# A change to a kernel

A Trainium2 kernel in raw Bass. Each change is traced through the code before it is run; then its result is given, and at the end why.

## The inputs

From the reference program:

~~~python
D_MODEL = 1024
BATCH = 1
SEQ = 1024
DEPTH = 1
DEC_BATCH = 8
DEC_SEQ = 8
PAST_LEN = 2048
PAGE_SIZE = 128
MIX_WIDTH = D_MODEL
DA_WIDTH = MIX_WIDTH // 2
DA_HEAD_DIM = 64
DA_HEADS = DA_WIDTH // (2 * DA_HEAD_DIM)
HG_WIDTH = MIX_WIDTH - DA_WIDTH
HG_EXPAND = 128
HG_HEADS = HG_WIDTH // HG_EXPAND
HG_DV = HG_WIDTH // HG_HEADS
HG_CHUNK = 64
Q_BLOCK = 128
N_GROUPS = 4
EXPERTS_PER_GROUP = 4
N_EXPERTS = N_GROUPS * EXPERTS_PER_GROUP
TOP_K_INNER = 2
EXPERT_FF = D_MODEL // 4
IN_COLS = 3 * DA_WIDTH + 4 * HG_WIDTH
EPS = 1e-6
NEG_INF = -1e30
kernel_name = "hymba_diffattn_hgrn2_hiermoe_step"
~~~

The reference program's inputs, by name, type and shape:

~~~text
x_prompt: float32 [1, 1024, 1024]
x_sample: float32 [8, 8, 1024]
cache_k: float32 [1, 160, 128, 4, 128]
cache_v: float32 [1, 160, 128, 4, 128]
state_hgrn: float32 [1, 8, 4, 128, 128]
page_table: int32 [8, 16]
norm1_w: float32 [1, 1024]
w_in: float32 [1, 1024, 3584]
q_norm_w: float32 [1, 64]
k_norm_w: float32 [1, 64]
lambda_q1: float32 [1, 64]
lambda_k1: float32 [1, 64]
lambda_q2: float32 [1, 64]
lambda_k2: float32 [1, 64]
subln_w: float32 [1, 128]
hg_lb: float32 [2, 512]
hg_norm_w: float32 [1, 128]
w_out: float32 [1, 1024, 1024]
norm2_w: float32 [1, 1024]
w_router_grp: float32 [1, 1024, 4]
b_router_grp: float32 [1, 4]
w_router_exp: float32 [1, 1024, 16]
b_router_exp: float32 [1, 16]
w_gate: float32 [1, 16, 1024, 256]
w_up: float32 [1, 16, 1024, 256]
w_down: float32 [1, 16, 256, 1024]
~~~

## The kernel

This version passes the check below. Parts that the changes do not touch are left out, as marked.

~~~python
from contextlib import ExitStack
import concourse.bass as bass
from concourse import mybir
F32 = mybir.dt.float32
F32R = mybir.dt.float32r
I32 = mybir.dt.int32
U8 = mybir.dt.uint8
ALU = mybir.AluOpType
ACT = mybir.ActivationFunctionType
AX = mybir.AxisListType
D = 1024
KD = D // 128
SEQ = 1024
NT = SEQ // 128
DB, DS = 8, 8
NS = DB * DS
TOK = SEQ + NS
TILES = NT + 1
GROUPS = [(0, 384), (384, 384), (768, 320)]
HEADS = 4
# ... lines 21 to 24 left out
NE, NG, EG = 16, 4, 4
# ... lines 26 to 28 left out
UP, DOWN = KD * 2 * FF, FC * D
# ... lines 30 to 42 left out
        self.eng, self.sem, self.n, self.turn, self.per = eng, sem, 0, 0, 0
# ... lines 44 to 54 left out
def rows(t):
    return 128 if t < NT else NS
def cols(t):
    return slice(t * 128, t * 128 + rows(t))
def build(nc, a, out):
    with ExitStack() as ctx:
        m = Named()
        sb = lambda n, s, dt=F32: ctx.enter_context(nc.sbuf_tensor(n, s, dt))
# ... lines 63 to 65 left out
        m.n1w = sb("n1w", [128, KD])
        m.n2w = sb("n2w", [128, KD])
        m.qw = sb("qw", [128, 1])
        m.kw = sb("kw", [128, 1])
        m.subw = sb("subw", [128, 1])
        m.hgw = sb("hgw", [128, 1])
# ... lines 72 to 89 stand in the diff
                norm_phase(nc, a, m)
                proj_phase(nc, a, out, m)
                attention_phase(nc, a, out, m)
            heads_and_decode_phase(nc, a, out, m)
        with ExitStack() as late:
            sb = lambda n, s, dt=F32: late.enter_context(nc.sbuf_tensor(n, s, dt))
# ... lines 96 to 102 left out
            m.expert_in = [late.enter_context(nc.semaphore(f"expert_in{r}")) for r in range(RING)]
            mix_phase(nc, a, m)
            moe_phase(nc, a, out, m)
def scope(nc, ctx):
    sb = lambda n, s, dt=F32: ctx.enter_context(nc.sbuf_tensor(n, s, dt))
    made = []
    def sem(n):
        made.append(ctx.enter_context(nc.semaphore(n)))
        return made[-1]
    sem.made = made
# ... lines 113 to 116 left out
def load_expert(sp, a, m, n):
    e, r = n % NG * EG + n // NG, n % RING
    up = m.ring[:, r * UP:r * UP + UP].rearrange("p (k f) -> p k f", k=KD)
# ... lines 120 to 128 left out
def norm_phase(nc, a, m):
    with ExitStack() as ctx:
        sb, sem = scope(nc, ctx)
# ... lines 132 to 134 left out
        xt = sb("n_xt", [128, 2, KD, 128])
# ... lines 136 to 155 left out
        block = ctx.enter_context(nc.Block())
        xp = a.x_prompt[0, :, :].rearrange("(t p) d -> t p d", p=128)
        SMALL = [(m.n1w[:, :], a.norm1_w[0, :].rearrange("(c p) -> p c", p=128)),
# ... lines 159 to 163 left out
                 (m.subw[:, :], column(a.subln_w[0, :], 128)),
                 (m.hgw[:, :], column(a.hg_norm_w[0, :], 128)),
                 (hb[:, :, :], a.hg_lb.rearrange("l (h p) -> p l h", p=128))]
        SMALL += [(lam[:, n, :], v[0, :].partition_broadcast(128)) for n, v in
                  enumerate((a.lambda_q1, a.lambda_k1, a.lambda_q2, a.lambda_k2))]
        @block.gpsimd
        def _(pool):
# ... lines 171 to 186 left out
            def rest(t, u, n):
                pool.wait_ge(rounded, t + 1)
                tok = bass.ds(t * 128, n)
                pool.tensor_tensor(m.xl[:, :, tok], xt[:, u, :, 0:n], m.xh[:, :, tok], ALU.subtract).then_inc(split, 1)
# ... lines 191 to 193 left out
            rest(NT, 0, NS)
# ... lines 195 to 197 left out
        def _(sp):
            def load(t, u, free):
                if free is not None:
                    sp.wait_ge(xs_ready, free)
                n = 128 if not isinstance(t, int) or t < NT else NS
# ... lines 203 to 206 left out
            with nc.allow_non_contiguous_dma("small weight vectors"):
                for dst, src in SMALL:
                    sp.dma_start(dst, src).then_inc(w_in, 16)
# ... lines 210 to 214 left out
        def _(act):
# ... lines 216 to 236 left out
            scale_tile(NT, 0, NS, NT // 2)
# ... lines 238 to 241 left out
        def _(pe):
# ... lines 243 to 258 left out
            transpose_tile(NT, 0, NS)
        @block.vector
        def _(dve):
# ... lines 262 to 267 left out
            step(dve.tensor_scalar(m.subw[:, :], m.subw[:, :], 1.0 - LAM_INIT, None, ALU.mult))
# ... lines 269 to 271 left out
            for n in range(2):
                step(dve.tensor_tensor(hb[:, n, :], hb[:, n, :], hm[:, :], ALU.subtract))
            step.wait()
            dve.sem_inc(small, 1)
            def evacuate(t, u, n):
# ... lines 277 to 283 left out
                dve.tensor_copy(m.xh[:, :, bass.ds(t * 128, n)], xt[:, u, :, 0:n]).then_inc(rounded, 1)
# ... lines 285 to 287 left out
            evacuate(NT, 0, NS)
            dve.wait_ge(small_exp, 2)
            step(dve.tensor_tensor(prod[:, 0, 0:1], dots[:, 1:2], dots[:, 0:1], ALU.subtract))
            step(dve.tensor_tensor(hs[:, :], hb[:, 0, :], hb[:, 1, :], ALU.add))
            step.wait()
            step(dve.tensor_scalar(m.coef[:, 1:2], prod[:, 0, 0:1], LAM_INIT, None, ALU.subtract))
# ... lines 294 to 299 left out
def proj_phase(nc, a, out, m):
# ... lines 301 to 304 left out
    with ExitStack() as ctx:
        sb, sem = scope(nc, ctx)
        w = sb("p_w", [128, 2, KD, 128])
        wh, wl = sb("p_wh", [128, 2, KD, 128], F32R), sb("p_wl", [128, 2, KD, 128], F32R)
        wv = sb("p_wv", [128, KD, 256])
        wvh, wvl = sb("p_wvh", [128, KD, 256], F32R), sb("p_wvl", [128, KD, 256], F32R)
# ... lines 311 to 317 left out
        v_stored = m.v_stored
# ... lines 319 to 321 left out
        block = ctx.enter_context(nc.Block())
        @block.sync
        def _(sp):
            with sp.Fori(0, HEADS) as t:
                for n in range(NC):
                    sp.wait_ge(w_ready, t * NC + n + 1)
                    sp.sem_inc(sp_gate, 1)
                    sp.dma_start(w[:, n, :, :], w_in_d[:, :, bass.ds(t * 128 + FIRST[n], 128)]).then_inc(w_in[n], 16)
                    if n == 1:
                        sp.wait_ge(wv_ready, t + 1)
                        sp.sem_inc(sp_gate, 1)
                        for j, c in enumerate(FIRST_V):
                            sp.dma_start(wv[:, :, j * 128:j * 128 + 128], w_in_d[:, :, bass.ds(t * 128 + c, 128)]).then_inc(wv_in, 16)
        @block.gpsimd
        def _(pool):
# ... lines 337 to 340 left out
            zi = m.zi[:, 0:SEQ, :].rearrange("h (t p) e -> h p t e", p=128)
            pool.sem_inc(v_left, 1)
            with pool.Fori(0, HEADS) as t:
                pool.wait_ge(v_read, t * TILES + TILES + 2)
                pool.sem_inc(gate, 1)
                pool.dma_start(vp[t, :, :, :], vs[:, 0:NT, 0:128]).then_inc(v_stored, 16)
                pool.dma_start(vsm[t, :, :], vs[0:NS, NT, 0:128]).then_inc(v_stored, 16)
                pool.dma_start(zi[t, :, :, :], vs[:, 0:NT, 128:256]).then_inc(v_stored, 16)
                pool.dma_start(m.zi[t, SEQ:TOK, :], vs[0:NS, NT, 128:256]).then_inc(v_stored, 16)
                pool.wait_ge(v_stored, t * 64 + 64)
                pool.sem_inc(v_left, 1)
        @block.tensor
        def _(pe):
            def project(t, n):
# ... lines 355 to 357 left out
                for k in range(KD):
                    for i, (left, right) in enumerate(((wh, m.xh), (wh, m.xl), (wl, m.xh))):
                        for g, (c0, w0) in enumerate(GROUPS):
                            ins = pe.matmul(m.ps[:, 3 * u + g, 0:w0], left[:, u, k, :], right[:, k, c0:c0 + w0],
                                            start=(k == 0 and i == 0), stop=(k == KD - 1 and i == 2))
                ins.then_inc(z_done, 1)
            def project_v(t, j):
                pe.wait_ge(v_read, t * TILES + j + (2 if j == 0 else 1))
                for k in range(KD):
                    for i, (left, right) in enumerate(((m.xh, wvh), (m.xh, wvl), (m.xl, wvh))):
                        ins = pe.matmul(m.ps[0:rows(j), 6 + j % 2, 0:256], left[:, k, cols(j)], right[:, k, :],
                                        start=(k == 0 and i == 0), stop=(k == KD - 1 and i == 2))
# ... lines 370 to 379 left out
        def _(act):
            def round_w(t, n):
                act.wait_ge(w_in[n], t * 16 + 16)
                act.wait_ge(z_done, t * NC + n + 1)
                act.activation(wh[:, n, :, :], w[:, n, :, :], ACT.Copy).then_inc(w_rounded, 1)
# ... lines 385 to 391 stand in the diff
            with act.Fori(0, HEADS) as t:
                round_w(t, 0)
                round_w(t, 1)
                act.wait_ge(wv_in, t * 32 + 32)
# ... lines 396 to 400 left out
        def _(dve):
            def rest_of_w(t, n):
                dve.wait_ge(w_rounded, t * NC + n + 1)
                dve.tensor_tensor(wl[:, n, :, :], w[:, n, :, :], wh[:, n, :, :], ALU.subtract).then_inc(w_ready, 1)
# ... lines 405 to 407 left out
            with dve.Fori(0, HEADS) as t:
# ... lines 409 to 411 left out
                dve.tensor_tensor(wvl[:, :, :], wv[:, :, :], wvh[:, :, :], ALU.subtract).then_inc(wv_ready, 1)
# ... lines 413 to 416 left out
def attention_phase(nc, a, out, m):
# ... lines 418 to 420 left out
    with ExitStack() as ctx:
        sb, sem = scope(nc, ctx)
        sq, sk, rq, rk, qT, kT = (sb(f"a_{n}", [128, TOK]) for n in ("sq", "sk", "rq", "rk", "qT", "kT"))
        v = sb("a_v", [128, NT, 128])
        kt = sb("a_kt", [128, TILES, 128])
        P = sb("a_P", [128, 2, SEQ])
        A = sb("a_A", [128, SEQ])
        AT = sb("a_AT", [128, SEQ])
        oT = sb("a_oT", [128, SEQ])
        so = sb("a_so", [128, SEQ])
        ro = sb("a_ro", [128, SEQ])
# ... lines 432 to 434 left out
        w = sb("a_w", [128, KD, 128])
        wh, wl = sb("a_wh", [128, 2, KD, 128], F32R), sb("a_wl", [128, 2, KD, 128], F32R)
        zs = sb("a_zs", [128, TOK])
# ... lines 438 to 454 left out
        head_done = sem("a_head_done")
        dve_step = sem("a_dve_step")
        old_sems, m.old_sems = m.old_sems, sem.made
        block = ctx.enter_context(nc.Block())
        flat = m.ps[:, :, :].rearrange("p b n -> p (b n)")
        @block.sync
        def _(sp):
# ... lines 462 to 465 left out
            with sp.Fori(0, HEADS) as h:
                def load_w(n):
                    sp.wait_ge(w_ready, h * NZ + n + 1)
                    sp.sem_inc(sp_gate, 1)
                    sp.dma_start(w[:, :, :], w_in_d[:, :, bass.ds(h * 128 + FIRST[n], 128)]).then_inc(w_in, 16)
# ... lines 471 to 477 left out
                sp.dma_start(ks[h, :, :], kt[0:NS, NT, :]).then_inc(stored, 16)
# ... lines 479 to 481 left out
        def _(pool):
# ... lines 483 to 486 left out
            with pool.Fori(0, HEADS) as h:
                pool.wait_ge(q_ready, h + 1)
                for mm in range(2):
                    o = m.qbd[64 * mm:64 * mm + 64, :, h, 8 * mm:8 * mm + 8]
                    i = qT[64 * mm:64 * mm + 64, SEQ:TOK].rearrange("p (b t) -> p b t", b=DB)
# ... lines 492 to 494 left out
                pool.tensor_copy(m.kS[:, h, :], kT[:, SEQ:TOK]).then_inc(saved, 1)
                pool.wait_ge(saved, h * 3 + 3 + 1)
                for n in range(NZ):
                    pool.wait_ge(z_read, h * UNITS + 3 * n + 3 + 1)
                    pool.sem_inc(pool_gate, 1)
# ... lines 500 to 505 stand in the diff
                for (c0, w0), b in zip(GROUPS, banks):
                    last = pe.matmul(m.ps[:, b, 0:w0], m.halves[:, :], s[:, c0:c0 + w0], start=True, stop=True)
                last.then_inc(meaned[n], 1)
            def prepare(h):
                if not (isinstance(h, int) and h == 0):
                    pe.wait_ge(exp_done, h * 16)
                for n, sn in enumerate((sq, sk)):
                    pe.wait_ge(squared[n], h + 1)
                    mean(n, sn, (3 * n, 3 * n + 1, 3 * n + 2))
            def head(h, prepare_next):
                pe.wait_ge(k_ready, h + 1)
                for t in range(TILES):
                    last = pe.transpose(m.ps[0:rows(t), 3 + t // 4, t % 4 * 128:t % 4 * 128 + 128],
                                        kT[:, cols(t)], m.ident[:, :])
                last.then_inc(kt_done, 1)
                pe.wait_ge(kt_ready, h + 1)
                def project(q):
                    if q == 0:
                        pe.wait_ge(o_read, h + 1)
                    n, (c0, w0) = q // 3, GROUPS[q % 3]
# ... lines 526 to 528 left out
                    for k in range(KD):
                        for j, (left, right) in enumerate(((wh, m.xh), (wh, m.xl), (wl, m.xh))):
                            ins = pe.matmul(m.ps[:, 7, 0:w0], left[:, n % 2, k, :], right[:, k, c0:c0 + w0],
                                            start=(k == 0 and j == 0), stop=(k == KD - 1 and j == 2))
                    ins.then_inc(z_done, 1)
                def score(i):
                    L = (i + 1) * 128
                    for mm in range(2):
                        if i:
                            pe.wait_ge(exp_done, h * 16 + 2 * i - 1 + mm)
                        for c in range(0, L, 512):
                            w0 = min(512, L - c)
                            last = pe.matmul(m.ps[:, 2 * mm + c // 512, 0:w0],
                                             qT[64 * mm:64 * mm + 64, i * 128:i * 128 + 128],
                                             kT[64 * mm:64 * mm + 64, c:c + w0], start=True, stop=True)
# ... lines 544 to 576 left out
        @block.scalar
        def _(act):
            act.sem_inc(o_read, 1)
            act.sem_inc(o_squared, 1)
            act.sem_inc(z_read, 1)
# ... lines 582 to 588 stand in the diff
                    act.wait_ge(meaned[n], h + 1)
                    for (c0, w0), b in zip(GROUPS, banks):
                        last = act.activation(rr[:, c0:c0 + w0], m.ps[:, b, 0:w0], ACT.Ln, bias=m.eps[:, :])
                    last.then_inc(ms_read[n], 1)
                    act.wait_ge(ms_read[n], h + 1)
                    act.activation(rr[:, :], rr[:, :], ACT.Exp, scale=-0.5).then_inc(r_ready[n], 1)
            def head(h, last):
# ... lines 596 to 598 left out
                def read_unit(q):
                    if q % 3 == 0:
                        act.wait_ge(z_left, h * NZ + q // 3 + 1)
                    c0, w0 = GROUPS[q % 3]
                    act.wait_ge(z_done, h * UNITS + q + 1)
                    act.activation(zs[:, c0:c0 + w0], m.ps[:, 7, 0:w0], ACT.Copy).then_inc(z_read, 1)
                def read_o(g):
                    act.wait_ge(av_done, h * NT + 4 * g + 4)
                    act.activation(oT[:, g * 512:g * 512 + 512], m.ps[:, 6, :], ACT.Copy)
                    return act.activation(so[:, g * 512:g * 512 + 512], m.ps[:, 6, :], ACT.Square)
                round_w(0)
                def exps(i):
                    L = (i + 1) * 128
# ... lines 612 to 616 left out
                for i in range(NT):
                    act.wait_ge(at_done, h * NT + i + 1 + 1)
                    L = (i + 1) * 128
# ... lines 620 to 627 left out
                    if i == 3:
                        act.wait_ge(head_done, h + 1)
# ... lines 630 to 637 left out
                for g in range(2):
                    ins = act.activation(ro[:, g * 512:g * 512 + 512], m.ps[:, 6 + g, :], ACT.Ln, bias=m.eps[:, :])
                ins.then_inc(o_read, 1)
                act.wait_ge(o_read, h + 1 + 1)
                act.activation(ro[:, :], ro[:, :], ACT.Exp, scale=-0.5).then_inc(ro_ready, 1)
# ... lines 643 to 646 left out
            head(HEADS - 1, True)
        @block.vector
        def _(dve):
            step = Steps(dve, dve_step)
# ... lines 651 to 657 stand in the diff
                dve.wait_ge(r_ready[1], h + 1)
                dve.scalar_tensor_tensor(kT[:, :], zk, m.kw[:, :], rk[:, :], ALU.mult, ALU.mult).then_inc(k_ready, 1)
            def head(h, prepare_next):
                dve.wait_ge(stored, h * 32 + 1)
# ... lines 662 to 664 left out
                dve.tensor_copy(kt[0:NS, NT, :], m.ps[0:NS, 5, 0:128]).then_inc(kt_ready, 1)
                def maxes(i):
                    L = (i + 1) * 128
# ... lines 668 to 674 left out
                def rest_of_w(n):
                    dve.wait_ge(w_rounded, h * NZ + n + 1)
                    dve.tensor_tensor(wl[:, n % 2, :, :], w[:, :, :], wh[:, n % 2, :, :], ALU.subtract).then_inc(w_ready, 1)
                maxes(0)
                rest_of_w(0)
                for i in range(NT):
                    L = (i + 1) * 128
# ... lines 682 to 690 left out
                                             ALU.mult, ALU.add).then_inc(a_ready, 1)
                    if i + 1 < NT:
                        maxes(i + 1)
                    if i in (1, 3):
# ... lines 695 to 701 stand in the diff
                step.begin(h, 42)
                head(h, lambda: prepare(h + 1))
                step.end(HEADS - 1)
            head(HEADS - 1, lambda: None)
def heads_and_decode_phase(nc, a, out, m):
    W = SEQ // 2
    WS = W + NS
    UT = W // 128
    UNITS = 2 * HEADS
    BLOCK = 32
# ... lines 712 to 718 stand in the diff
        z = {n: sb(f"h_z{n}", [128, WS]) for n in "fqg"}
        si, ti, xi, sh, gt = (sb(f"h_{n}", [128, BLOCK], I32) for n in ("si", "ti", "xi", "sh", "gt"))
        mask = sb("h_mask", [128, BLOCKED, BLOCK], U8)
        diag = sb("h_diag", [128, BLOCK])
        keep = sb("h_keep", [128, WS])
        tiny = sb("h_tiny", [128, 1])
        sn, b, bk, oT, so, q, kk = (sb(f"h_{n}", [128, WS]) for n in ("sn", "b", "bk", "oT", "so", "q", "kk"))
# ... lines 726 to 735 left out
        vblk = sb("h_vblk", [NS, DB, 128])
# ... lines 737 to 752 left out
        K = sb("d_K", [128, KR, PG, 512])
        V = sb("d_V", [128, VR, PG, 512])
# ... lines 755 to 773 left out
        k_in = [sem(f"d_k_in{n}") for n in range(KR)]
        dv_in = [sem(f"d_v_in{n}") for n in range(VR)]
# ... lines 776 to 784 left out
        qd = nc.dram_tensor("qd", (DB, 128, HEADS * 32), F32, kind="Internal").ap()
        qd_out = sem("d_qd_out")
        block = ctx.enter_context(nc.Block())
# ... lines 788 to 792 left out
        def wide(n):
            return WS if n % 2 else W
# ... lines 795 to 798 left out
        def rounds(n):
            return ((0, W), (W, NS)) if n % 2 else ((0, W),)
# ... lines 801 to 803 left out
            even = ("ket0",), ("mean0", "mean1"), ("u", "out0")
            keys_in, last_means, states_in = odd if n % 2 else even
            turns += [(n, name) for name in keys_in if n < UNITS]
            turns += [(n - 1, name) for name in last_means if n]
            turns += [(n, name) for name in states_in if n < UNITS]
# ... lines 809 to 815 stand in the diff
            c = 1 << lv
            wd = wide(n) if lv < SAMPLE_LEVELS else W
            x = t[:, 0:wd].rearrange("p (n two c) -> p n two c", two=2, c=c)
            return x[:, :, 0, :], x[:, :, 1, :], x[:, :, 0, c - 1:c].to_broadcast([128, wd // (2 * c), c])
        def level_cols(i):
            return i % 3 * (UT + 1) * BLOCK
        def load_z(eng, n, name, place):
            h, c0 = n // 2, n % 2 * W
            eng.dma_start(z[name][:, 0:wide(n)], m.zT[place, h, :, c0:c0 + wide(n)]).then_inc(z_in[name], 16)
        def load_v(eng, n):
            h, u = n // 2, n % 2
            zi = m.zi[h, u * W:u * W + W, :].rearrange("(t p) e -> p t e", p=128)
            eng.dma_start(v[:, u, 0:UT, :], zi).then_inc(v_in[u], 16)
            if u:
                eng.dma_start(v[0:NS, u, UT, :], m.zi[h, SEQ:TOK, :]).then_inc(v_in[u], 16)
        def load_states(eng, h):
            for n in range(DB):
                eng.dma_start(vblk[n * DS:n * DS + DS, n, :], m.zi[h, SEQ + n * DS:SEQ + n * DS + DS, :]).then_inc(vblk_in, 16)
            eng.dma_start(Ss[:, :, :], a.state_hgrn[0, :, h, :, :].rearrange("b k v -> k b v")).then_inc(s_in, 16)
        @block.sync
        def _(sp):
# ... lines 837 to 847 left out
            def load_keys(g):
                pages = pages_of[g] = page_numbers(g)
                if g >= KR:
                    sp.wait_ge(kt_ready, g - KR + 1)
                for j, page in enumerate(pages):
                    sp.dma_start(K[:, g % KR, j, :], kc[page, :, :]).then_inc(k_in[g % KR], 16)
            def load_values(g):
                pages = pages_of.pop(g)
                if g >= VR:
                    sp.wait_ge(group_done, g - VR + 1)
                for j, page in enumerate(pages):
                    sp.dma_start(V[:, g % VR, j, :], vc[page, :, :]).then_inc(dv_in[g % VR], 16)
# ... lines 860 to 869 left out
            def next_keys(n, i):
                g = (n + 1) * NPG + KR + i
                if g < DB * NPG:
                    load_keys(g)
            def next_values(n, i):
                g = n * NPG + VR + i
                if g < DB * NPG:
                    load_values(g)
            for g in range(KR):
                load_keys(g)
            sp.dma_start(qd.rearrange("n p m -> p n m"), m.qbd[:, :, :, :].rearrange("p n h t -> p n (h t)")).then_inc(qd_out, 16)
            load_keys(KR)
# ... lines 882 to 886 left out
            for g in range(VR):
                load_values(g)
            for g in range(KR + 1, NPG + KR):
# ... lines 890 to 903 left out
        def _(pool):
# ... lines 905 to 917 left out
            pool.memset(keep[:, 0:W].rearrange("p (n c) -> p n c", c=128)[:, :, 0:1], 0.0).then_inc(pool_step, 1)
            pool.memset(keep[:, W:WS].rearrange("p (n c) -> p n c", c=DS)[:, :, 0:1], 0.0).then_inc(pool_step, 1)
# ... lines 920 to 933 left out
            for n in range(UNITS):
                u, w = n % 2, wide(n)
# ... lines 936 to 947 left out
        def _(pe):
            def strips(n, i, left, right, some):
                c0 = level_cols(i)
                for t in range(some):
                    for s in range(4 if t < UT else 2):
                        c = slice(t * 128 + s * BLOCK, t * 128 + s * BLOCK + BLOCK)
                        ins = pe.matmul(m.ps[BLOCK * s:BLOCK * s + BLOCK, LEV, c0 + t * BLOCK:c0 + t * BLOCK + BLOCK],
# ... lines 955 to 984 left out
            def turn_keys(n):
# ... lines 986 to 991 left out
                if n % 2:
                    pe.wait_ge(o_read, before(n))
                    pe.transpose(m.ps[0:NS, turn_bank(n, "ket1"), 0:128], sn[:, W:WS], m.ident[:, :]).then_inc(ket_done, 1)
# ... lines 995 to 1004 left out
            def sample_states(n):
# ... lines 1006 to 1009 left out
                for g in range(2):
                    pe.matmul(m.ps[:, turn_bank(n, f"us{g}"), :], ket[0:NS, UT, :],
                              vblk[:, 4 * g:4 * g + 4, :].rearrange("p b e -> p (b e)"), start=True, stop=True).then_inc(us_done, 1)
            def output(n):
# ... lines 1014 to 1027 left out
                if u:
                    p = m.ps[:, turn_bank(n, "out1"), :]
                    for i in range(DB):
                        pe.matmul(p[:, i * DS:i * DS + DS], Ss[:, i, :], qe[:, u, W + i * DS:W + i * DS + DS],
                                  start=(i == 0), stop=False, skip_group_check=True)
                    pe.matmul(p[:, 0:NS], v[0:NS, u, UT, :], AT[0:NS, UT, 0:NS], start=False, stop=True,
                              skip_group_check=True).then_inc(o_done, 1)
            def mean(n):
                for i, (c, w) in enumerate(rounds(n)):
# ... lines 1037 to 1040 left out
            def score(n):
# ... lines 1042 to 1053 left out
                for h in range(HEADS):
                    ins = pe.matmul(m.ps[32 * h:32 * h + 32, NEW, 0:DS], m.qbd[:, n, h, :],
                                    m.kS[:, h, n * DS:n * DS + DS], start=True, stop=True)
# ... lines 1057 to 1065 left out
            def values(n, g):
                i = n * NPG + g
                pe.wait_ge(pt_ready, i + 1)
                pe.wait_ge(dv_in[i % VR], (i // VR + 1) * PG * 16)
                if g == 0:
                    pe.wait_ge(new_read, n + 1)
                for j in range(PG):
                    for h in range(HEADS):
                        ins = pe.matmul(m.ps[32 * h:32 * h + 32, NEW, 384:512], PT[:, i % 2, j * 128 + 32 * h:j * 128 + 32 * h + 32],
                                        V[:, i % VR, j, h * 128:h * 128 + 128],
# ... lines 1076 to 1109 left out
            pe.matmul(m.ps[:, S0, 0:HEADS * NS], m.ones[:, :], P[:, 0:HEADS * NS], start=True, stop=True).then_inc(d_meaned, 1)
        @block.scalar
        def _(act):
            def gates(n):
                w = wide(n)
# ... lines 1115 to 1127 left out
            def logs(n):
                w, h = wide(n), n // 2
# ... lines 1130 to 1137 left out
            def decays(n):
                u, w = n % 2, wide(n)
# ... lines 1140 to 1146 left out
                bp = b[:, 0:W].rearrange("p (n c) -> p n c", c=128)[:, :, 127:128]
                act.activation(eB[:, u, 0:UT].unsqueeze(2), bp, ACT.Exp)
                if u:
                    bs = b[:, W:WS].rearrange("p (n c) -> p n c", c=DS)[:, :, DS - 1:DS]
# ... lines 1151 to 1160 left out
            def level_exps(n, first, last):
                for lv in range(first, last):
                    wd = wide(n) if lv < SAMPLE_LEVELS else W
# ... lines 1164 to 1166 left out
            def turned_keys(n):
# ... lines 1168 to 1173 left out
                if n % 2:
                    act.wait_ge(ket_done, before(n) + 2)
                    act.activation(ket[0:NS, UT, :], m.ps[0:NS, turn_bank(n, "ket1"), 0:128], ACT.Copy).then_inc(ket_read, 1)
            def assemble(n):
# ... lines 1178 to 1186 left out
                for s in range(4):
                    some = tiles(n) if s < 2 else UT
                    c = slice(s * BLOCK, s * BLOCK + BLOCK)
                    ins = act.activation(AT[c, 0:some, c], ATc[c, 0:some, :], ACT.Copy)
                ins.then_inc(at_ready, 1)
            def squares(n):
                if n:
                    act.wait_ge(normed, n)
                for i, (c, w) in enumerate(rounds(n)):
                    act.wait_ge(o_done, before(n) + i + 1)
                    p = m.ps[:, turn_bank(n, f"out{i}"), 0:w]
                    act.activation(oT[:, c:c + w], p, ACT.Copy)
# ... lines 1199 to 1209 left out
            def norm(n):
                for i, (c, w) in enumerate(rounds(n)):
# ... lines 1212 to 1214 left out
                w = wide(n)
# ... lines 1216 to 1267 left out
            w = HEADS * NS
            act.wait_ge(o_ready, DB)
            act.activation(P[:, 0:w], m.kS[:, :, :].rearrange("p h t -> p (h t)"), ACT.Square).then_inc(o_squared, 1)
# ... lines 1271 to 1276 left out
        def _(dve):
            step = Steps(dve, dve_step)
            def queries(n):
                w = wide(n)
                dve.wait_ge(sig["q"], n + 1)
                dve.tensor_tensor(q[:, 0:w], q[:, 0:w], z["q"][:, 0:w], ALU.mult).then_inc(q_ready, 1)
            def cumulate(n):
                w = wide(n)
# ... lines 1285 to 1288 left out
            def with_keys(n):
                w = wide(n)
                dve.wait_ge(b_ready, n + 1)
                dve.wait_ge(lnk_ready, n + 1)
                dve.tensor_tensor(bk[:, 0:w], b[:, 0:w], bk[:, 0:w], ALU.subtract).then_inc(bk_ready, 1)
                dve.wait_ge(bk_ready, n + 1)
                dve.wait_ge(kk_ready, n + 1)
                for c0, c1, c in ((0, W, 128), (W, WS, DS))[0:1 + n % 2]:
                    ends = b[:, c0:c1].rearrange("p (n c) -> p n c", c=c)[:, :, c - 1:c].to_broadcast([128, (c1 - c0) // c, c])
                    ins = dve.tensor_tensor(sn[:, c0:c1].rearrange("p (n c) -> p n c", c=c), ends,
                                            bk[:, c0:c1].rearrange("p (n c) -> p n c", c=c), ALU.subtract)
                ins.then_inc(kd_sub, 1)
            def subs(n, lv):
# ... lines 1302 to 1306 left out
                dve.tensor_tensor(xe, br, ke, ALU.subtract)
                dve.tensor_tensor(xo, bo, br, ALU.subtract).then_inc(sub_done, 1)
# ... lines 1309 to 1347 left out
            def finish(n):
                w = wide(n)
                dve.wait_ge(ro_ready, n + 1)
                dve.scalar_tensor_tensor(oT[:, 0:w], oT[:, 0:w], m.hgw[:, :], so[:, 0:w], ALU.mult, ALU.mult).then_inc(normed, 1)
                dve.wait_ge(normed, n + 1)
                dve.wait_ge(g_ready, n + 1)
                dve.tensor_tensor(gate_of(n), oT[:, 0:w], gate_of(n), ALU.mult).then_inc(gated, 1)
            def keys(n, g):
                i = n * NPG + g
                dve.wait_ge(k_in[i % KR], (i // KR + 1) * PG * 16)
                if g == 0 and n:
                    dve.wait_ge(scored, n)
                kv = K[:, i % KR, :, :].rearrange("p j (c k) -> p c j k", k=32)
# ... lines 1361 to 1381 left out
            def picked_out(n):
                dve.wait_ge(picked, n + 1)
                dve.tensor_copy(m.kS[:, :, n * DS:n * DS + DS], OT.rearrange("p (h t) -> p h t", h=HEADS)).then_inc(o_ready, 1)
# ... lines 1385 to 1447 left out
                    subs(n + 1, 6)
                    keys(n + 1, 3)
            collect(UNITS - 1)
            picked_out(UNITS - 1)
# ... lines 1452 to 1458 stand in the diff
        sb, sem = scope(nc, ctx)
        WS = 4
        wst = m.ring[:, UP:2 * UP].rearrange("p (c n) -> p c n", c=WS)
        woh, wol = sb("m_woh", [128, KD, D], F32R), sb("m_wol", [128, KD, D], F32R)
        mh, ml = sb("m_mh", [128, 2, KD, 128], F32R), sb("m_ml", [128, 2, KD, 128], F32R)
        xT = m.ring[:, RING * UP + 2 * DOWN:RING * UP + 3 * DOWN].rearrange("p (u k n) -> p u k n", u=2, k=KD)
        wr = sb("m_wr", [128, KD, NR])
# ... lines 1466 to 1476 left out
        before = sb("m_before", [128, 128])
# ... lines 1478 to 1493 left out
        over = sb("m_over", [1, SLOTS, NE])
        ef = sb("m_ef", [1, SLOTS])
        third = sb("m_third", [1, SLOTS], I32)
        wo_in = [sem(f"m_wo_in{c}") for c in range(WS)]
# ... lines 1498 to 1503 stand in the diff
            "mixed", "h_ready", "squared", "hs_ready", "transposed", "evacuated", "routed", "logits"))
        act_step, dve_step, pool_step = sem("m_act_step"), sem("m_dve_step"), sem("m_pool_step")
        shifted, exp_done, v_diff, exp2_done = (sem(f"m_{n}") for n in ("shifted", "exp_done", "v_diff", "exp2_done"))
        hn_stored = [sem("m_hn_stored0"), sem("m_hn_stored1")]
        y_stored, spare_stored = [sem("m_y_stored0"), sem("m_y_stored1")], sem("m_spare_stored")
        sel_ready, counted, placed, listed = (sem(f"m_{n}") for n in ("sel_ready", "counted", "placed", "listed"))
        block = ctx.enter_context(nc.Block())
# ... lines 1511 to 1515 left out
        def _(sp):
# ... lines 1517 to 1520 left out
            def store(t):
# ... lines 1522 to 1524 left out
                if t == 0:
                    for c in (TOK, TOK + 128):
# ... lines 1527 to 1529 left out
            for k in range(KD):
# ... lines 1531 to 1542 left out
            sp.wait_ge(w_split, KD)
# ... lines 1544 to 1555 left out
        def _(pool):
            step = Steps(pool, pool_step)
            def do(ins):
                step(ins)
                step.wait()
            def split_mix(t):
                u, n = t % 2, rows(t)
# ... lines 1563 to 1571 stand in the diff
            for e in range(EG):
                do(pool.memset(place[:, :, e:e + 1], float(EG - e)))
            do(pool.memset(before[:, :], 0.0))
            do(pool.affine_select(out=before[:, :], in_=before[:, :], compare_op=ALU.is_ge, fill=1.0,
                                  base=0, pattern=[[-1, 128]], channel_multiplier=1))
            do(pool.memset(valid[:, :], 1.0))
            do(pool.memset(valid[NS:128, NT:TILES], 0.0))
# ... lines 1579 to 1582 left out
            do(pool.iota(nobody[:, :, :], [[0, (SLOTS + 1) // 2], [128, 2]], base=TOK + 1, channel_multiplier=1,
# ... lines 1584 to 1587 left out
            for j in range(TOP):
                do(pool.memset(value[NS:128, j, NT, 0:1], 0.0))
            for t in range(2, TILES):
                split_mix(t)
        POOL_ALL = EG + 7 + 2 * TOP + 4 - 1
        @block.tensor
        def _(pe):
            def project(t):
# ... lines 1596 to 1602 stand in the diff
                        if t == 0 and b == 0:
                            pe.wait_ge(w_split, k + 1)
                        for i, (left, right) in enumerate(((mh, woh), (mh, wol), (ml, woh))):
                            ins = pe.matmul(m.ps[0:n, 2 * u + b, :], left[:, u, k, 0:n], right[:, k, b * 512:b * 512 + 512],
                                            start=(k == 0 and i == 0), stop=(k == KD - 1 and i == 2))
                    ins.then_inc(mixed, 1)
            def route(t):
# ... lines 1610 to 1624 left out
                for k in range(KD):
                    ins = pe.matmul(m.ps[0:n, 6 + u, 0:NR], xT[:, u, k, 0:n], wr[:, k, :],
                                    start=(k == 0), stop=(k == KD - 1))
# ... lines 1628 to 1642 left out
            for t in range(TILES):
                if t + 1 < TILES:
                    project(t + 1)
                route(t)
            count()
# ... lines 1648 to 1653 stand in the diff
                act.activation(woh[:, k, :], wst[:, k % WS, :], ACT.Copy).then_inc(w_rounded, 1)
            step = Steps(act, act_step)
            for t in range(TILES):
                u, n = t % 2, rows(t)
# ... lines 1658 to 1673 left out
        def _(dve):
            step = Steps(dve, dve_step)
            def add_x(t):
                u, n = t % 2, rows(t)
                dve.wait_ge(x_in[u], (t // 2 + 1) * 16)
                for b in range(2):
                    dve.wait_ge(mixed, 2 * t + b + 1)
                    c = slice(b * 512, b * 512 + 512)
                    dve.tensor_tensor(xb[0:n, u, c], m.ps[0:n, 2 * u + b, :], xb[0:n, u, c], ALU.add).then_inc(h_ready, 1)
            for k in range(KD):
                dve.wait_ge(w_rounded, k + 1)
                dve.tensor_tensor(wol[:, k, :], wst[:, k % WS, :], woh[:, k, :], ALU.subtract).then_inc(w_split, 1)
# ... lines 1686 to 1701 left out
            wide = lambda x: x[:, :].unsqueeze(2).to_broadcast([128, TILES, EG])
# ... lines 1703 to 1705 left out
            def first_max(oh, x, mx):
                do(dve.tensor_reduce(mx[:, :], x, AX.X, ALU.max))
                do(dve.tensor_tensor(oh[:, :, :], x, wide(mx), ALU.is_equal))
                do(dve.tensor_tensor(oh[:, :, :], oh[:, :, :], place[:, :, :], ALU.mult))
                do(dve.tensor_reduce(tm[:, :], oh[:, :, :], AX.X, ALU.max))
                do(dve.tensor_tensor(oh[:, :, :], place[:, :, :], wide(tm), ALU.is_equal))
            G = LG[:, :, 0:NG]
            first_max(ohg, G, gm)
            do(dve.tensor_tensor(t4[:, :, :], G, wide(gm), ALU.subtract))
# ... lines 1715 to 1724 left out
            do(dve.tensor_tensor(w2[:, :], v2[:, :], v1[:, :], ALU.subtract))
# ... lines 1726 to 1731 left out
            for j, w in enumerate((w1, w2)):
# ... lines 1733 to 1748 left out
            do(dve.tensor_tensor(base[:, :], cumf[:, :], tl[:, :], ALU.subtract))
# ... lines 1750 to 1753 left out
            for n, s in enumerate((sel1, sel2)):
# ... lines 1755 to 1779 left out
            do(dve.tensor_scalar(m.slot_from[:, :], m.ps[:, 2, 0:SLOTS], 1.0, 0.0, ALU.subtract, ALU.max))
# ... lines 1781 to 1783 left out
            do(dve.scalar_tensor_tensor(m.slot_to[:, :], empty[:, :], 1.0, someone[:, :], ALU.subtract, ALU.add))
            do(dve.tensor_copy(m.slot_w[:, :], m.ps[:, 2, SLOTS:2 * SLOTS]))
def moe_phase(nc, a, out, m):
    XR = 4
    ALWAYS = TOP * TOK // 128
    with ExitStack() as ctx:
        sb, sem = scope(nc, ctx)
        up_w = m.ring[:, 0:RING * UP].rearrange("p (r k f) -> p r k f", r=RING, k=KD)
# ... lines 1792 to 1794 left out
        xgT = sb("e_xgT", [128, 2, KD, 128])
# ... lines 1796 to 1806 left out
        block = ctx.enter_context(nc.Block())
        @block.sync
        def _(sp):
# ... lines 1810 to 1825 left out
            sp.dma_start(out.y_sample.rearrange("b t d -> (b t) d"), m.y_rows[SEQ:TOK, :]).then_inc(y_stored, 16)
            sp.wait_ge(y_stored, 16 * (NT // 2 + 1))
        @block.gpsimd
        def _(pool):
            def gather(i):
                if i >= XR:
                    pool.wait_ge(x_turned, i - XR + 1)
                pool.indirect_dma_start(xg[:, i % XR, :], None, m.hn_rows,
                                        bass.IndirectOffsetOnAxis(ap=m.slot_from[:, i:i + 1], axis=0)).then_inc(x_in[i % XR], 16)
            def scatter(i):
# ... lines 1836 to 1839 left out
                pool.indirect_dma_start(m.y_rows, bass.IndirectOffsetOnAxis(ap=m.slot_to[:, i:i + 1], axis=0),
# ... lines 1841 to 1848 left out
        def _(pe):
            used = pe.value_load(m.cum[0:1, NE - 1:NE], min_val=0, max_val=SLOTS)
            def turn_x(i):
# ... lines 1852 to 1854 left out
                def full():
                    for k in range(KD):
# ... lines 1857 to 1870 left out
            def up(i):
# ... lines 1872 to 1876 left out
                def full():
                    for k in range(KD):
                        ins = pe.matmul(m.ps[:, 2 + u, :], xgT[:, u, k, :], up_k[:, bass.ds(r * KD + k, 1), :].squeeze(1),
                                        start=(k == 0), stop=(k == KD - 1))
# ... lines 1881 to 1884 left out
            def down(i):
# ... lines 1886 to 1899 left out
                def full():
                    for b in range(2):
                        for f in range(FC):
                            ins = pe.matmul(m.ps[:, 6 + b, :], hT[:, u, f * 128:f * 128 + 128],
                                            down_w[:, bass.ds(r * FC + f, 1), b * 512:b * 512 + 512].squeeze(1),
# ... lines 1905 to 1967 left out
_OUTS = [("y_prompt", (1, SEQ, D)), ("y_sample", (DB, DS, D)), ("k_prompt", (1, 1, SEQ, HEADS, 128)),
         ("v_prompt", (1, 1, SEQ, HEADS, 128)), ("hgrn_prompt", (1, 1, HEADS, 128, 128)),
         ("k_sample", (1, DB, DS, HEADS, 128)), ("v_sample", (1, DB, DS, HEADS, 128)),
         ("hgrn_sample", (1, DB, HEADS, 128, 128))]
def kernel(**inputs):
# ... lines 1973 to 1977 left out
    for name in _INS:
        x = _np.ascontiguousarray(inputs[name])
        arrays[f"in_{name}"] = x
        a.__dict__[name] = nc.dram_tensor(f"in_{name}", x.shape, mybir.dt.from_np(x.dtype), kind="ExternalInput").ap()
    for name, shape in _OUTS:
        out.__dict__[name] = nc.dram_tensor(f"out_{name}", shape, F32, kind="ExternalOutput").ap()
# ... lines 1984 to 1986 left out
~~~

## The check

Each version is built for the chip and then run in the instruction-level simulator with its race detector on. The run must end, and the outputs must be finite and agree with the reference within bounds. A version can fail by a data race, a semaphore race, a deadlock, NaN or inf, wrong values, a read of memory that it has not written, or a refusal by the build. The simulator fills memory that was never written with NaN and refuses most reads of bytes that still belong to an earlier tile.

## Change 1, to the kernel above

~~~diff
--- before.py
+++ after.py
@@ -72,18 +72,21 @@
         m.coef = sb("coef", [128, 2])
         m.lb = sb("lb", [128, HEADS])
         m.lb1 = sb("lb1", [128, HEADS])
-        m.mixT = sb("mixT", [128, KD, TOK])
+        m.mixH = sb("mixH", [128, HEADS, TOK])
+        m.mixS = sb("mixS", [128, HEADS, NS])
+        m.mix_rows = nc.dram_tensor("mix_rows", (HEADS, 128, SEQ), F32, kind="Internal").ap()
         m.hn_rows = nc.dram_tensor("hn_rows", (TOK, D), F32, kind="Internal").ap()
         m.y_rows = nc.dram_tensor("y_rows", (TOK + 256, D), F32, kind="Internal").ap()
         m.zT = nc.dram_tensor("zT", (3, HEADS, 128, TOK), F32, kind="Internal").ap()
         m.zi = nc.dram_tensor("zi", (HEADS, TOK, 128), F32, kind="Internal").ap()
         m.ps = ctx.enter_context(nc.psum_tensor("ps", [128, 8, 512], F32))
-        m.z_stored, m.v_stored = (ctx.enter_context(nc.semaphore(n)) for n in ("z_stored", "v_stored"))
+        m.z_stored, m.v_stored, m.mix_stored = (ctx.enter_context(nc.semaphore(n)) for n in ("z_stored", "v_stored", "mix_stored"))
         with ExitStack() as middle:
             m.qbd = middle.enter_context(nc.sbuf_tensor("qbd", [128, DB, HEADS, 32], F32))
             m.kS = middle.enter_context(nc.sbuf_tensor("kS", [128, HEADS, NS], F32))
             with ExitStack() as early:
                 m.xh = early.enter_context(nc.sbuf_tensor("xh", [128, KD, TOK], F32R))
+                m.mixA = early.enter_context(nc.sbuf_tensor("mixA", [128, HEADS, TOK], F32))
                 m.halves = early.enter_context(nc.sbuf_tensor("halves", [128, 128], F32))
                 m.causal = early.enter_context(nc.sbuf_tensor("causal", [128, 128], F32))
                 m.xl = early.enter_context(nc.sbuf_tensor("xl", [128, KD, TOK], F32R))
@@ -385,7 +388,7 @@
             def read(t, n):
                 act.wait_ge(z_done, t * NC + n + 3)
                 for g, (c0, w0) in enumerate(GROUPS):
-                    dst = m.mixT[:, bass.ds(t + HEADS * n, 1), c0:c0 + w0].squeeze(1)
+                    dst = (m.mixA, m.mixH)[n][:, bass.ds(t, 1), c0:c0 + w0].squeeze(1)
                     ins = act.activation(dst, m.ps[:, 3 * n + g, 0:w0], ACT.Copy)
                 ins.then_inc(z_read, 1)
             act.sem_inc(z_read, 2)
@@ -500,6 +503,9 @@
                     pool.dma_start(m.zT[n, h, :, :], zs[:, :]).then_inc(m.z_stored, 16)
                     pool.wait_ge(m.z_stored, h * NZ * 16 + n * 16 + 16)
                     pool.sem_inc(z_left, 1)
+                pool.wait_ge(head_done, h + 1 + 1)
+                pool.dma_start(m.mix_rows[h, :, :], m.mixA[:, h, 0:SEQ]).then_inc(m.mix_stored, 16)
+            pool.wait_ge(m.mix_stored, HEADS * 16)
         @block.tensor
         def _(pe):
             def mean(n, s, banks):
@@ -582,7 +588,7 @@
             load_ln_exp(nc, act)
             def squares(h):
                 for n, s in enumerate((sq, sk)):
-                    z = m.mixT[:, bass.ds(h + HEADS * n, 1), :].squeeze(1)
+                    z = (m.mixA, m.mixH)[n][:, bass.ds(h, 1), :].squeeze(1)
                     act.activation(s[:, :], z, ACT.Square).then_inc(squared[n], 1)
             def norms(h):
                 for n, (rr, banks) in enumerate(((rq, (0, 1, 2)), (rk, (3, 4, 5)))):
@@ -651,7 +657,7 @@
             dve.sem_inc(head_done, 1)
             dve.sem_inc(w_ready, 1)
             def prepare(h):
-                zq, zk = (m.mixT[:, bass.ds(h + HEADS * n, 1), :].squeeze(1) for n in range(2))
+                zq, zk = (mix[:, bass.ds(h, 1), :].squeeze(1) for mix in (m.mixA, m.mixH))
                 dve.wait_ge(r_ready[0], h + 1)
                 dve.wait_ge(saved, h * 3 + 1)
                 dve.scalar_tensor_tensor(qT[:, :], zq, m.qw[:, :], rq[:, :], ALU.mult, ALU.mult).then_inc(q_ready, 1)
@@ -695,7 +701,7 @@
                         rest_of_w(1 + i // 2)
                 prepare_next()
                 dve.wait_ge(ro_ready, h + 1)
-                dve.scalar_tensor_tensor(m.mixT[:, h, 0:SEQ], oT[:, :], m.subw[:, :], ro[:, :],
+                dve.scalar_tensor_tensor(m.mixA[:, h, 0:SEQ], oT[:, :], m.subw[:, :], ro[:, :],
                                          ALU.mult, ALU.mult).then_inc(head_done, 1)
             prepare(0)
             with dve.Fori(0, HEADS - 1) as h:
@@ -712,7 +718,7 @@
     BLOCKED = 5
     LEV, TURN, S0, NEW = 0, 1, 3, 7
     KEYS = PAGES * PAGE
-    KR, VR = 2, 3
+    KR, VR = 3, 4
     assert UNITS == DB
     with ExitStack() as ctx:
         sb, sem = scope(nc, ctx)
@@ -809,7 +815,7 @@
         def turn_bank(n, name):
             return TURN + turns.index((n, name)) % 2
         def gate_of(n):
-            return m.mixT[:, n // 2 + HEADS, n % 2 * W:n % 2 * W + wide(n)]
+            return m.mixH[:, n // 2, n % 2 * W:n % 2 * W + wide(n)]
         def unit_cols(t):
             return slice(t * 128, t * 128 + (128 if t < UT else NS))
         def halves(t, lv, n):
@@ -1452,7 +1458,7 @@
             finish(UNITS - 1)
             dve.wait_ge(d_ready, 1)
             ro = P[:, HEADS * NS:2 * HEADS * NS].rearrange("p (h t) -> p h t", h=HEADS)
-            dve.scalar_tensor_tensor(m.mixT[:, 0:HEADS, SEQ:TOK], m.kS[:, :, :], m.subw[:, :], ro, ALU.mult, ALU.mult)
+            dve.scalar_tensor_tensor(m.mixS[:, :, :], m.kS[:, :, :], m.subw[:, :], ro, ALU.mult, ALU.mult)
 def mix_phase(nc, a, m):
     NR = NG + NE
     with ExitStack() as ctx:
@@ -1498,6 +1504,7 @@
         wr_in = sem("m_wr_in")
         x_in = [sem("m_x_in0"), sem("m_x_in1")]
         gate = sem("m_gate")
+        mixA, mix_in = sb("m_mixA", [128, HEADS, SEQ]), [sem("m_mix_in0"), sem("m_mix_in1")]
         w_rounded, w_split, mix_rounded, mix_split = (sem(f"m_{n}") for n in (
             "w_rounded", "w_split", "mix_rounded", "mix_split"))
         mixed, h_ready, squared, hs_ready, transposed, evacuated, routed, logits = (sem(f"m_{n}") for n in (
@@ -1563,9 +1570,15 @@
                 if t >= 2:
                     pool.wait_ge(mixed, 2 * (t - 1))
                     pool.sem_inc(gate, 1)
-                pool.tensor_copy(mh[:, u, :, 0:n], m.mixT[:, :, cols(t)]).then_inc(mix_rounded, 1)
-                pool.wait_ge(mix_rounded, t + 1)
-                pool.tensor_tensor(ml[:, u, :, 0:n], m.mixT[:, :, cols(t)], mh[:, u, :, 0:n], ALU.subtract).then_inc(mix_split, 1)
+                o, g = mixA[:, :, cols(t)] if t < NT else m.mixS[:, :, :], m.mixH[:, :, cols(t)]
+                ho, hg = mh[:, u, 0:HEADS, 0:n], mh[:, u, HEADS:KD, 0:n]
+                pool.tensor_copy(hg, g).then_inc(mix_rounded, 1)
+                if t in (0, 2):
+                    pool.wait_ge(mix_in[t // 2], 16)
+                pool.tensor_copy(ho, o).then_inc(mix_rounded, 1)
+                pool.wait_ge(mix_rounded, 2 * t + 2)
+                pool.tensor_tensor(ml[:, u, HEADS:KD, 0:n], g, hg, ALU.subtract).then_inc(mix_split, 1)
+                pool.tensor_tensor(ml[:, u, 0:HEADS, 0:n], o, ho, ALU.subtract).then_inc(mix_split, 1)
             split_mix(0)
             split_mix(1)
             do(pool.memset(LG[:, :, :], 0.0))
@@ -1596,7 +1609,7 @@
                 u, n = t % 2, rows(t)
                 for b in range(2):
                     if b == 0:
-                        pe.wait_ge(mix_split, t + 1)
+                        pe.wait_ge(mix_split, 2 * t + 2)
                     if t >= 2:
                         pe.wait_ge(h_ready, 2 * (t - 2) + b + 1)
                     for k in range(KD):
@@ -1648,6 +1661,8 @@
             list_rows()
         @block.scalar
         def _(act):
+            for i, c in enumerate((slice(0, 256), slice(256, SEQ))):
+                act.dma_start(mixA[:, :, c], m.mix_rows[:, :, c].rearrange("h p n -> p h n")).then_inc(mix_in[i], 16)
             load_ln_exp(nc, act)
             for k in range(KD):
                 act.wait_ge(wo_in[k % WS], (k // WS + 1) * 16)
~~~

### Trace

1. The hunks, in order.
   - Allocation: `mixT` [128,8,1088] becomes `mixH` [128,4,1088], `mixS` [128,4,64], an early `mixA` [128,4,1088] and DRAM `mix_rows`, with a new semaphore `mix_stored`.
   - proj `read`, attention `squares`, `prepare` and the head's last write take `mixA` or `mixH`.
   - Attention Pool adds a wait on `head_done`, a store, and a final wait for 64.
   - Decode: `KR, VR = 3, 4`. `gate_of` uses `mixH`. The last write goes to `mixS`.
   - mix: a new `mixA` and `mix_in` pair, a four-instruction `split_mix`, the PE wait 2t+2, and two loads on the Activation queue.

2. Space.
   - Early phases: 34816 bytes become 17408 + 1024 + 17408, so growth is 1024. The printed attention buffers plus mixH, mixS, mixA, xh, xl, qbd, kS, halves and causal come to about 199936 bytes, against about 212992 usable (the Trainium skill's SBUF page gives about 208 KiB). Small buffers are left out, so the total is not closed, but the margin is about 13 KB before them.
   - Decode: `keys(n + 1, 3)` points to NPG = 4. With 16 pages that makes PG = 4. One ring slot is 4*512*4 = 8192, so two more slots are 16384. The freed amount is 34816 - 18432 = 16384. Net zero.
   - mix: the new `mixA` is 4*1024*4 = 16384. Net zero again. moe shrinks.

3. proj `read`. For t = 0, n = 0 the destination is `mixA[:,0,...]`; for n = 1 it is `mixH[:,0,...]`. At t = 3 both use index 3, within 4. The three groups fill columns 0:1088. Formerly the indices were t and t + 4, the same data. `squares(h)` and `prepare(h)` read the same pair, so every byte has its writer under the new name.

4. Does the Pool store see the finished head? DVE starts with `dve.sem_inc(head_done, 1)`, and each head's final instruction on `mixA[:, h, 0:SEQ]` adds 1. After head 0 the value is 2, and Pool waits for 0+1+1 = 2. Head 2: 4 against 4. Head 3: 5 against 5. The increment rides on the writing instruction, so it is a completion signal. Source [128,1024] and destination [128,1024] match. The other waits in this loop are followed by `sem_inc(pool_gate, 1)` and this one is not, but no printed wait reads that gate, and `load_keys` likewise goes from wait to DMA directly. The wait itself orders the DMA issue.

5. Can that wait close a cycle? At the end of Pool trip h, DVE must finish head h, which first runs `prepare(h + 1)`.
   - That needs `saved` >= 3(h+1)+1. Pool made those three saves (two qbd halves and kS) earlier in trip h.
   - `read_unit` of head h needs `z_left` up to h*3+3. With a starting 1 (the initial increment is left out), Pool supplies up to 3h+4 before the new wait.
   - The r_ready, meaned and squared chain lies between ACT, PE and DVE.
   - Pool trip h+1 waits for `q_ready` h+2, which `prepare(h + 1)` gives before head_done. Nothing printed in head h needs trip h+1. At the last head `prepare_next` is empty. No cycle appears.

6. Lifetime of early `mixA`. Nothing rewrites columns 0:SEQ of head h after head h. Four DMAs share `mix_stored`, but the only wait is for `HEADS * 16` = 64, the full total, so the Trainium skill's warning on partial counts does not bite. The wait sits inside the block, before `early` is released. `mix_stored` is outside `sem.made`, so it is not among the recycled semaphores.

7. Rings with KR = 3. Preload: keys 0, 1, 2, then `load_keys(3)` waits for kt_ready >= 1; values 0..3 have no wait; keys 4, 5, 6 wait for 2, 3, 4. Before, keys 3, 4, 5 waited for 2, 3, 4, so the thresholds are the same.
   - `next_keys(0, i)`: g = 7+i waits for 5+i; previously 6+i waited for 5+i. At n = 6 only g = 31 remains, so all 32 groups are covered.
   - `next_values(0, i)`: g = 4+i waits for group_done 1+i, as before; n = 6 gives 28..31 and n = 7 gives none.
   - The reader sides use `i % KR`, `i // KR + 1`, `i % VR` and `i // VR + 1`. Slot reuse: key 3 goes to slot 0 after kt_ready 1, meaning key 0 is turned. Value 4 goes to slot 0 after group_done 1. One ring semaphore never has two groups in flight, because reuse follows consumption.

8. Page values alive on SP. Keys 0..3 hold four groups before values start popping; formerly three. In steady state the lead is 4+KR-VR = 3 groups in both versions, and each key load placed before its value load adds one. `page_numbers` and the call order are left out, so a register limit cannot be checked here. It remains a modest risk.

9. `gate_of(n)`: n = 0 gives `mixH[:,0,0:512]`, n = 1 gives 512:1088, n = 7 gives index 3, columns 512:1088. All of mixH is overwritten with gated outputs, as with old index n//2+4. The decode result: `mixS`, kS and ro are all [128,4,64]. Legal for VectorE in SBUF.

10. mix loads. ACT issues mix_rows[:, :, 0:256] as p h n into `mixA[:, :, 0:256]`, [128,4,256] on both sides, then 256:1024. The rows were fully written (step 6) and the phases are separated by Blocks. A plain fp32 copy without cast on the ACT queue is legal under the Trainium skill's DMA page. Each piece has its own semaphore.

11. `split_mix`.
    - t = 0: copy hg; wait mix_in[0] >= 16; copy ho; wait mix_rounded >= 2; two subtracts make mix_split 2.
    - t = 1: columns 128:256 are in the first piece, already waited for by Pool; mix_rounded 4, mix_split 4.
    - t = 2: the `mixed` wait is 2, PE done with slot 0; then mix_in[1] before columns 256:384.
    - t = 7: columns 896:1024, inside SEQ.
    - t = 8: mixS and mixH 1024:1088, n = 64; mix_rounded 18, mix_split 18.

    All operands are SBUF. Halves 0:4 and 4:8 of mh match the old concatenation, so the wo rows still pair. The subtracts read mh after a wait for both copies, which satisfies the Pool ordering caution too.

12. PE waits for `mix_split, 2 * t + 2`: t = 0 needs 2, t = 8 needs 18, exactly the totals. `POOL_ALL` counts pool_step only, and the new instructions do not use `do`, so it holds. The ACT loads wait on nothing, so no loop through Pool exists.

13. Weighing. No fault follows from the printed lines. The riskiest new access is the Pool store of `mixA[:, h, 0:SEQ]`, whose source is also freed afterwards; `pool.wait_ge(head_done, h + 1 + 1)` and `pool.wait_ge(m.mix_stored, HEADS * 16)` close it. What remains is unseen: a leftover use of mixT, early space, or SP registers, each of which would be a build refusal. The forecast is that the version passes.

Verdict before the run: it passes the check (chance of passing: 84 in 100).

### Result

The version passed the check. It also gave the right result on a Trainium2 chip.

## Why change 1 passed

A near version failed with a semaphore race:

~~~text
SemaphoreRace: Pool (I-9557) waits for semaphore $114 m_mix_in >= 16, which can be met by Activation (I-10332) (incremented it to 16) and also by Activation (I-10333) (incremented it to 32): on hardware the wait may pass after either.
~~~

From that version to this one:

~~~diff
--- before.py
+++ after.py
@@ -1505,5 +1505,5 @@
         x_in = [sem("m_x_in0"), sem("m_x_in1")]
         gate = sem("m_gate")
-        mixA, mix_in = sb("m_mixA", [128, HEADS, SEQ]), sem("m_mix_in")
+        mixA, mix_in = sb("m_mixA", [128, HEADS, SEQ]), [sem("m_mix_in0"), sem("m_mix_in1")]
         w_rounded, w_split, mix_rounded, mix_split = (sem(f"m_{n}") for n in (
             "w_rounded", "w_split", "mix_rounded", "mix_split"))
@@ -1575,5 +1575,5 @@
                 pool.tensor_copy(hg, g).then_inc(mix_rounded, 1)
                 if t in (0, 2):
-                    pool.wait_ge(mix_in, 16 + t // 2 * 16)
+                    pool.wait_ge(mix_in[t // 2], 16)
                 pool.tensor_copy(ho, o).then_inc(mix_rounded, 1)
                 pool.wait_ge(mix_rounded, 2 * t + 2)
@@ -1662,6 +1662,6 @@
         @block.scalar
         def _(act):
-            for c in (slice(0, 256), slice(256, SEQ)):
-                act.dma_start(mixA[:, :, c], m.mix_rows[:, :, c].rearrange("h p n -> p h n")).then_inc(mix_in, 16)
+            for i, c in enumerate((slice(0, 256), slice(256, SEQ))):
+                act.dma_start(mixA[:, :, c], m.mix_rows[:, :, c].rearrange("h p n -> p h n")).then_inc(mix_in[i], 16)
             load_ln_exp(nc, act)
             for k in range(KD):
~~~

The easiest place to break is the reload of the attention half in the mix phase. Activation issues two DMAs into `mixA`, columns 0:256 and 256:1024, with nothing between them. Pool waits at t = 0 for the first and at t = 2 for the second.

The near version counted both pieces on one `m_mix_in` and waited `16 + t // 2 * 16`. Its message says that the wait for 16 can be met by I-10332 or by I-10333, so passing it does not show that columns 0:256 have landed. The message states that rule. The Trainium skill's DMA page agrees: a DMA's 16 arrives in parts from engines that finish independently, and two DMAs in flight on one semaphore can fill each other's count.

Here `.then_inc(mix_in[i], 16)` and `pool.wait_ge(mix_in[t // 2], 16)` give each piece its own count. Tile 1 reads columns 128:256, covered by the first wait; tiles 3 to 7 are covered by the second.

`mix_stored` does carry four DMAs, but its only wait is for the full `HEADS * 16` = 64, which no subset can reach. It stands before `mixA` of the early scope is released.

The trace in hindsight. Steps 10 and 11 decide the case: a semaphore per piece, waited for before the first tile of each.

Step 4, "The other waits in this loop are followed by `sem_inc(pool_gate, 1)`", is false. Of the printed waits only the one on `z_read` is; those on `q_ready`, `saved` and `m.z_stored` are not.

Step 13 ranks the Pool store as riskiest; the run of the near version points at the reload.

Step 2 left the early space total open, step 5 rested on an unseen `z_left` start, and step 8 on the left-out `page_numbers`. The build and the run settle all three, as well as any leftover `mixT`. PG = 4 in step 2 was inferred.

To carry over. When a change splits a load into several DMAs and waits for each piece separately, check that each piece has its own semaphore, or that each later piece's increment is ordered after the wait for the earlier pieces or after their increments; a shared one is also sound where the only wait is for the full total.
